# A change to a kernel

A Trainium2 kernel in Tile for eight cores. Each change is traced through the code before it is run; then its result is given, and at the end why.

## The inputs

From the reference program:

~~~python
D_MODEL = 2048
BATCH = 1
SEQ = 256
DEPTH = 1
N_HEADS = 8
HEAD_DIM = 64
ATTN_W = N_HEADS * 2 * HEAD_DIM
Q_BLOCK = 128
CONV_CH = 1024
CONV_WIDTH = 31
NUM_BUCKETS = 32
MAX_DISTANCE = 128
D_FF = 5632
N_IN = 3 * ATTN_W + 2 * CONV_CH + 2 * D_MODEL
NEG_INF = -1e30
kernel_name = "hybrid_diffattn_conformer_conv_gated"
_first_inputs = setup_float32
_narrow_inputs = setup_float32
~~~

The reference program's inputs, by name, type and shape, before any split over the cores:

~~~text
x: bfloat16 [1, 256, 2048]
ffn1_norm_g: bfloat16 [1, 2048]
ffn1_w_gate: bfloat16 [1, 2048, 5632]
ffn1_w_up: bfloat16 [1, 2048, 5632]
ffn1_w_down: bfloat16 [1, 5632, 2048]
mix_norm_g: bfloat16 [1, 2048]
w_in: bfloat16 [1, 2048, 9216]
rel_bias_table: bfloat16 [32, 8]
lambda_q1: bfloat16 [1, 64]
lambda_k1: bfloat16 [1, 64]
lambda_q2: bfloat16 [1, 64]
lambda_k2: bfloat16 [1, 64]
attn_head_norm_g: bfloat16 [1, 128]
w_attn_branch: bfloat16 [1, 1024, 2048]
conv_dw_w: bfloat16 [1, 31, 1024]
conv_dw_b: bfloat16 [1, 1024]
conv_ln_g: bfloat16 [1, 1024]
conv_ln_b: bfloat16 [1, 1024]
w_conv_branch: bfloat16 [1, 1024, 2048]
w_out: bfloat16 [1, 2048, 2048]
ffn2_norm_g: bfloat16 [1, 2048]
ffn2_w_gate: bfloat16 [1, 2048, 5632]
ffn2_w_up: bfloat16 [1, 2048, 5632]
ffn2_w_down: bfloat16 [1, 5632, 2048]
final_norm_g: bfloat16 [2048]
~~~

## The kernel

This version passes the check below.

~~~python
import numpy as np
import ml_dtypes
import concourse.bass as bass
from concourse import mybir
BF = mybir.dt.bfloat16
F32 = mybir.dt.float32
ET = mybir.EngineType
F16 = mybir.dt.float16
I32 = mybir.dt.int32
ACT = mybir.ActivationFunctionType
ALU = mybir.AluOpType
AX = mybir.AxisListType
AXES = ("core_a", "core_b", "hbm")
GROUPS = [list(range(8))]
TOK = 16
def input_shard_spec():
    col = (None, None, AXES)
    row = (None, AXES, None)
    return {
        "ffn1_w_gate": col,
        "ffn1_w_up": col,
        "ffn1_w_down": row,
        "ffn2_w_gate": col,
        "ffn2_w_up": col,
        "ffn2_w_down": row,
        "w_attn_branch": col,
        "w_conv_branch": col,
        "w_out": row,
        "rel_bias_table": (None, AXES),
        "conv_dw_w": col,
        "conv_dw_b": (None, AXES),
        "conv_ln_g": (None, AXES),
        "conv_ln_b": (None, AXES),
    }
def _bucket(n):
    n = np.asarray(n)
    nf = np.maximum(n, 1).astype(np.float32)
    large = 16 + (np.log(nf / np.float32(16)) / np.float32(np.log(8.0)) * np.float32(16)).astype(np.int32)
    return np.where(n < 16, n, np.minimum(large, 31))
def _consts():
    c = np.zeros((128, 416), np.float32)
    c[:, :128] = np.eye(128)
    t = np.arange(128) % TOK
    c[np.arange(128), 128 + t] = 0.25
    c[np.arange(128), 144 + t] = 0.5
    c[np.arange(128), 287 - np.arange(128)] = 1.0
    c[:, 288:] = np.kron(np.eye(TOK), np.ones((8, 8)))
    rel = 255 - np.arange(384)
    onehot = np.zeros((33, 384), np.float32)
    onehot[_bucket(np.maximum(rel, 0)), np.arange(384)] = 1.0
    onehot[:, rel < 0] = 0.0
    onehot[32, rel < 0] = -1e30
    return c.astype(ml_dtypes.bfloat16), onehot.astype(ml_dtypes.bfloat16)
class Kernel:
    def __init__(self, tc, ins, outs):
        self.tc, self.nc, self.ins, self.out = tc, tc.nc, ins, outs[0]
    def load_gu(self, name, piece, W, sg, su):
        nc, ins = self.nc, self.ins
        g = ins[f"{name}_w_gate"][0].rearrange("(c p) f -> p c f", p=128)
        u = ins[f"{name}_w_up"][0].rearrange("(c p) f -> p c f", p=128)
        f0, w = ((0, 384), (384, 320))[piece]
        q = nc.sync
        for kg in range(4):
            t = self.wpool.tile([128, 4, 2 * w], BF, name=f"w{piece}{kg}", tag=f"w{piece}{kg}")
            up = (w, 384) if piece == 0 else (384, 256)
            for c in range(0, 4):
                for step, dst, src in ((sg, slice(0, w), g[:, :, f0 : f0 + w]), (su, slice(up[0], up[0] + up[1]), u[:, :, f0 : f0 + up[1]])):
                    if c % step == 0:
                        q.dma_start(out=t[:, c : c + step, dst], in_=src[:, kg * 4 + c : kg * 4 + c + step, :])
            if piece == 1:
                q.dma_start(out=t[:, :, 320:384], in_=u[:, kg * 4 : kg * 4 + 4, f0 + 256 : f0 + 320])
            W[piece, kg] = t
    def load_down(self, name, w, tiles):
        d = self.ins[f"{name}_w_down"][0]
        for c in range(0, 2048, w):
            for j in range(5):
                self.nc.sync.dma_start(out=tiles[j][:, c : c + w], in_=d[j * 128 : j * 128 + 128, c : c + w])
            self.nc.sync.dma_start(out=self.dtail[0:64, c : c + w], in_=d[640:704, c : c + w])
        return tiles + [self.dtail[:]]
    def out_cols(self, t, kk, i):
        return t.rearrange("f (c k p) -> f k c p", k=2, p=128)[:, kk, 4 * i : 4 * i + 4, :]
    def lhs_gu(self, W, c, j):
        kg, cc = c // 4, c % 4
        if j < 3:
            t = W[0, kg]
            return t[:, cc, j * 128 : (j + 1) * 128], t[:, cc, 384 + j * 128 : 512 + j * 128]
        t = W[1, kg]
        if j < 5:
            o = (j - 3) * 128
            return t[:, cc, o : o + 128], t[:, cc, 384 + o : 512 + o]
        return (t[:, cc, 256:384],)
    def gu_matmul(self, W, j, rhs, n, acc=None, cs=range(16)):
        nc = self.nc
        if acc is None:
            acc = self.acc.tile([128, 2, 256], F32, name="acc", tag="acc")
        for c in cs:
            for i, l in enumerate(self.lhs_gu(W, c, j)):
                nc.tensor.matmul(
                    acc[:, i, 0:n], l, rhs(c), start=(c == 0 and i == 0), stop=(c == 15), skip_group_check=True
                )
        return acc
    def gu_epilogue(self, acc, j, act, lo, n):
        for f in self.gu_steps(acc, j, act, lo, n):
            f()
    def gu_steps(self, acc, j, act, lo, n):
        nc = self.nc
        P = 128 if j < 5 else 64
        G = acc[0:P, 0, 0:n]
        U = acc[:, 1, 0:n] if j < 5 else acc[64:128, 0, 0:n]
        th = self.tmp.tile([128, 256], F32, name="th", tag="f1", bufs=8)
        tm = self.tmp.tile([128, 256], F32, name="tm", tag="f1", bufs=8)
        return (
            lambda: nc.scalar.activation(th[0:P, 0:n], G, ACT.Tanh, scale=0.5),
            lambda: nc.vector.scalar_tensor_tensor(tm[0:P, 0:n], th[0:P, 0:n], 1.0, G, ALU.add, ALU.mult),
            lambda: nc.vector.tensor_tensor(act[0:P, lo : lo + n], tm[0:P, 0:n], U, ALU.mult),
        )
    def down(self, D, acts, h, n, part, mid=None):
        nc = self.nc
        ps = self.mm.tile([128, 512], F32, name="mm", tag="mm")
        for j in range(6):
            if mid and j == mid[0]:
                mid[1]()
            nc.tensor.matmul(ps[:], acts[j][:, h * 128 : (h + 1) * 128], self.out_cols(D[j], n // 2, n % 2), start=(j == 0), stop=(j == 5))
        self.evac(part[:, n * 512 : (n + 1) * 512], ps[:], n)
    def evac(self, out, in_, n):
        if n % 2 == 0:
            self.nc.vector.tensor_copy(out, in_)
        else:
            self.nc.scalar.copy(out, in_)
    def send(self, out, in_, **kw):
        sem = self.cc.sems[self.nsem]
        self.nsem += 1
        inc = self.cc.remote_dma_broadcast_einops(out, in_, remote_sem=sem, **kw)
        self.cc.wait_inc(sem, inc, acquire=[out])
    def a2a(self, part, recv, kk):
        s = slice(kk * 1024, (kk + 1) * 1024)
        self.send(recv[kk][:], part[:, s], rearrange="R (S t) c -> S (R t) c")
    def reduce(self, recv, sel, resid, g, kk, st=None, mid=None):
        nc = self.nc
        if st is None:
            xn = self.res.tile([128, 16, TOK], F32, name="xn", tag="xn")
            xg = self.tmp.tile([128, 16, TOK], F32, name="xg", tag="f1", bufs=8)
            sq = self.tmp.tile([128, 16, TOK], F32, name="sq", tag="f1", bufs=8)
            s1 = self.tmp.tile([128, 2, TOK], F32, name="s1", tag="s1")
            st = xn, s1, xg, sq
        xn, s1, xg, sq = st
        ps = self.sm.tile([128, 8, TOK], F32, name="red", tag="sm")
        for c in range(8):
            nc.tensor.matmul(ps[:, c, :], recv[kk][:, c * 128 : c * 128 + 128], sel, start=True, stop=True, skip_group_check=True)
        s = slice(kk * 8, kk * 8 + 8)
        nc.vector.tensor_tensor(xn[:, s, :], ps[:], resid[:, s, :], ALU.add)
        nc.scalar.activation(sq[:, s, :], xn[:, s, :], ACT.Square)
        gk = g.rearrange("p (c k) -> p k c", k=2)[:, kk, :]
        if mid:
            mid()
        nc.vector.tensor_reduce(s1[:, kk, :], sq[:, s, :].rearrange("p c t -> p t c"), AX.X, ALU.add)
        nc.gpsimd.tensor_tensor(xg[:, s, :], xn[:, s, :], gk.unsqueeze(2).to_broadcast([128, 8, TOK]), ALU.mult)
        return st
    def powm(self, out, in_, scale, eps):
        nc = self.nc
        p = out.shape[0]
        nc.vector.tensor_scalar(out, in_, scale, eps, ALU.mult, ALU.add)
        nc.gpsimd.tensor_tensor(out, out, self.mhalf[0:p, :], ALU.pow)
    def norm_b1(self, s1, eps=1e-6):
        nc = self.nc
        ps = self.sm.tile([TOK, 1], F32, name="ssb", tag="sm")
        for kk in range(2):
            nc.tensor.matmul(ps[:], s1[:, kk, :], self.ones[:, 0:1], start=(kk == 0), stop=(kk == 1))
        r = self.tmp.tile([TOK, 1], F32, name="ry", tag="ry")
        self.powm(r[:], ps[:], 1.0 / 2048, eps)
        return r
    def norm_b2(self, r, xg, hall):
        nc = self.nc
        ps = self.sm.tile([128, TOK], F32, name="ssc", tag="sm")
        nc.tensor.matmul(ps[:], r[:].to_broadcast([TOK, 128]), self.identf[0:TOK, 0:TOK], start=True, stop=True)
        hp = self.pay.tile([128, 16, TOK], F16, name="hp", tag="hp")
        nc.vector.tensor_tensor(hp[:], xg[:], ps[:].unsqueeze(1).to_broadcast([128, 16, TOK]), ALU.mult)
        self.send(hall[:], hp[:].rearrange("p c t -> p (c t)"), repeat="R p f -> S p R f")
    def run(self):
        tc, nc, ins = self.tc, self.nc, self.ins
        cb, oh = _consts()
        d_cb, self.d_oh = nc.inline_tensor(cb, "k_cb"), nc.inline_tensor(oh, "k_oh")
        toep = nc.dram_tensor("toep", [1, 384], BF)
        with (
            tc.sbuf_pool(name="w", bufs=1) as self.wpool,
            tc.sbuf_pool(name="cst", bufs=1) as cst,
            tc.sbuf_pool(name="rx", bufs=1) as rx,
            tc.sbuf_pool(name="tok", bufs=4) as tokp,
            tc.sbuf_pool(name="tmp", bufs=2) as self.tmp,
            tc.sbuf_pool(name="pay", bufs=2) as self.pay,
            tc.sbuf_pool(name="res", bufs=4) as self.res,
            tc.sbuf_pool(name="act", bufs=1) as actp,
            tc.psum_pool(name="acc", bufs=3) as self.acc,
            tc.psum_pool(name="mm", bufs=2) as self.mm,
            tc.psum_pool(name="sm", bufs=3) as self.sm,
        ):
            recv = [[[rx.tile([128, 1024], BF, name=f"rv{s}{h}{k}") for k in range(2)] for h in range(2)] for s in range(2)]
            hall = [[rx.tile([128, 8, 256], F16, name=f"hl{s}{h}") for h in range(2)] for s in range(2)]
            mix = [hall[1][h][:].bitcast(BF).rearrange("p r f -> p (r f)").rearrange("p (i r f) -> p i r f", i=2, r=8) for h in range(2)]
            oall = [mix[h][:, 0, :, :] for h in range(2)]
            uall = [mix[h][:, 1, :, :] for h in range(2)]
            stat = [rx.tile([128, 8, 2], F32, name=f"st{h}") for h in range(2)]
            self.rst = [rx.tile([128, 8], F32, name=f"rst{h}") for h in range(2)]
            recv.append(recv[0])
            hall.append(hall[0])
            shared = [t[:] for s in recv[:2] for h in s for t in h]
            shared += [t[:] for s in hall[:2] for t in s] + [t[:] for t in self.rst + stat]
            self.mhalf = cst.tile([128, 1], F32, name="mhalf")
            nc.gpsimd.memset(self.mhalf[:], -0.5)
            warm = cst.tile([128, 1], F32, name="warm")
            nc.scalar.activation(warm[:], self.mhalf[:], ACT.Tanh)
            xt = [tokp.tile([128, 2048], BF, name="tokt", tag="tokt") for _ in range(2)]
            cbt = cst.tile([128, 416], BF, name="cbt")
            for h in range(2):
                for k in range(2):
                    s = slice(k * 1024, (k + 1) * 1024)
                    nc.sync.dma_start(out=xt[h][:, s], in_=ins["x"][0, h * 128 : (h + 1) * 128, s])
                if h == 0:
                    nc.sync.dma_start(out=cbt[:], in_=d_cb[:, :])
            self.ident = ident = cbt[:, 0:128]
            sel_ffn, sel_out = cbt[:, 128:144], cbt[:, 144:160]
            gnm = ("ffn1_norm_g", "mix_norm_g", "ffn2_norm_g", "final_norm_g")
            self.ones = ones = cst.tile([128, 128], F32, name="ones")
            nc.gpsimd.memset(ones[:], 1.0)
            rows = cst.tile([103, 128], BF, name="rows")
            nc.gpsimd.memset(rows[:], 0.0)
            nc.scalar.dma_start(out=rows[0:16, :], in_=ins["ffn1_norm_g"][0].rearrange("(c p) -> c p", p=128))
            tab = cst.tile([33, 1], BF, name="tab")
            nc.gpsimd.memset(tab[:], 1.0)
            self.identf = cst.tile([128, 128], F32, name="identf")
            self.mask = cst.tile([128, 128], F32, name="mask")
            self.gfT = cst.tile([128, 256], BF, name="gfT")
            self.cbt = cbt
            self.flip = cbt[:, 160:288]
            self.oht = cst.tile([33, 384], BF, name="oht", tag="oht")
            W1 = {}
            self.load_gu("ffn1", 0, W1, 2, 2)
            self.load_gu("ffn1", 1, W1, 4, 4)
            pid = nc.sync.partition_id()
            with tc.collective(replica_groups=GROUPS, shared_outs=shared, sems=32) as self.cc:
                self.nsem = 0
                with tc.manual_schedule(engines={ET.PE}):
                    self.body(xt, ident, W1, pid, recv, hall, oall, uall, stat, actp, cst, tokp, rows,
                              sel_ffn, sel_out, tab, toep)
    def body(self, xt, ident, W1, pid, recv, hall, oall, uall, stat, actp, cst, tokp, rows,
             sel_ffn, sel_out, tab, toep):
        tc, nc, ins = self.tc, self.nc, self.ins
        ones = self.ones
        h0 = self.wpool.tile([128, 16, 256], F16, name="h0", tag="h0wb")
        xh = [tokp.tile([128, 2048], F16, name="xh", tag="tokt") for _ in range(2)]
        ss = [cst.tile([128, 4], F32, name=f"ss{h}") for h in range(2)]
        xr = [cst.tile([128, 1], F32, name=f"xr{h}") for h in range(2)]
        xd = [cst.tile([128, 128], F16, name=f"xd{h}") for h in range(2)]
        g1 = cst.tile([128, 16], F32, name="g1")
        def sq_act(h, a, b, i):
            nc.scalar.activation(xh[h][:, a:b], xt[h][:, a:b], ACT.Square, accum_out=ss[h][:, i : i + 1])
        def x_scale(h, n):
            nc.vector.tensor_reduce(xr[h][:], ss[h][:, 0:n], AX.X, ALU.add)
            self.powm(xr[h][:], xr[h][:], 1.0 / 2048, 1e-6)
            nc.vector.tensor_scalar(xd[h][:], ident, xr[h][:], None, ALU.mult)
        def x_t(h, q):
            ps = (self.mm if q == 3 else self.sm).tile([128, 4, 128], F32, name="xT", tag="mm" if q == 3 else "sm")
            for i in range(4):
                c = q * 4 + i
                nc.tensor.matmul(ps[:, i, :], xt[h][:, c * 128 : c * 128 + 128], xd[h][:], start=True, stop=True, skip_group_check=True)
            dst = h0[:, q * 4 : q * 4 + 4, h * 128 : (h + 1) * 128]
            if q % 2 == 0:
                nc.vector.tensor_tensor(dst, ps[:], g1[:, q * 4 : q * 4 + 4].unsqueeze(2).to_broadcast([128, 4, 128]), ALU.mult)
            else:
                for i in range(4):
                    c = q * 4 + i
                    nc.scalar.mul(h0[:, c, h * 128 : (h + 1) * 128], ps[:, i, :], g1[:, c : c + 1])
        acts = [actp.tile([128, 256], BF, name=f"act{j}") for j in range(6)]
        nc.gpsimd.memset(acts[5][64:128, :], 0.0)
        self.dtail = self.wpool.tile([128, 2048], BF, name="dtail", tag="dtail")
        nc.gpsimd.memset(self.dtail[64:128, :], 0.0)
        accs = [self.acc.tile([128, 2, 256], F32, name="acc", tag="acc") for _ in range(3)]
        def p0(h, kg):
            s = slice(h * 128, h * 128 + 128)
            cj = [(c, j) for c in range(kg * 4, kg * 4 + 4) for j in range(3)]
            if kg == 3:
                cj.sort(key=lambda x: x[1])
            for c, j in cj:
                for i, l in enumerate(self.lhs_gu(W1, c, j)):
                    nc.tensor.matmul(accs[j][:, i, s], l, h0[:, c, s], start=(c == 0 and i == 0 and h == 0), stop=(c == 15), skip_group_check=True)
        with tc.manual_schedule(engines={ET.DVE, ET.Activation, ET.Pool}):
            wu = self.mm.tile([128, 128], F32, name="wu", tag="mm")
            for _ in range(11):
                nc.tensor.matmul(wu[:], ones[:], ones[:], start=True, stop=True)
            for k in range(2):
                a = k * 1024
                sq_act(0, a, a + 512, 2 * k)
                s = slice(a + 512, a + 1024)
                nc.vector.scalar_tensor_tensor(xh[0][:, s], xt[0][:, s], 1.0, xt[0][:, s], ALU.mult, ALU.mult, accum_out=ss[0][:, 2 * k + 1 : 2 * k + 2])
            gp = self.sm.tile([128, 16], BF, name="gp", tag="sm")
            nc.tensor.transpose(gp[:], rows[0:16, :], ident[0:16, 0:16])
            x_scale(0, 4)
            nc.vector.tensor_copy(g1[:], gp[:])
            sq_act(1, 0, 1024, 0)
            sq_act(1, 1024, 2048, 1)
            for q in range(4):
                x_t(0, q)
            x_scale(1, 2)
            p0(0, 0)
            for q in range(4):
                x_t(1, q)
            nc.gpsimd.dma_start(out=self.gfT[:], in_=bass.AP(ins["final_norm_g"], 0, [[0, TOK], [256, 8], [1, 256]]))
            for i, nm in enumerate(("mix_norm_g", "ffn2_norm_g", "final_norm_g")):
                src = ins[nm][0] if nm != "final_norm_g" else ins[nm]
                nc.gpsimd.dma_start(out=rows[16 * i + 16 : 16 * i + 32, :], in_=src.rearrange("(c p) -> c p", p=128))
            nc.gpsimd.dma_start(out=tab[0:32, :], in_=ins["rel_bias_table"][:, :])
            nc.gpsimd.dma_start(out=self.oht[:], in_=self.d_oh[:, :])
            nc.gpsimd.dma_start(out=rows[68:99, :], in_=ins["conv_dw_w"][0])
            for i, nm in enumerate(("conv_dw_b", "conv_ln_g", "conv_ln_b", "attn_head_norm_g")):
                nc.gpsimd.dma_start(out=rows[64 + i : 65 + i, :], in_=ins[nm][0:1, :])
            for i, nm in enumerate(("lambda_q1", "lambda_k1", "lambda_q2", "lambda_k2")):
                nc.gpsimd.dma_start(out=rows[99 + i : 100 + i, 0:64], in_=ins[nm][0:1, :])
        nc.gpsimd.tensor_copy(self.identf[:], ident)
        nc.gpsimd.tensor_copy(self.mask[:], self.cbt[:, 288:416])
        xs = [tokp.tile([TOK, 2048], BF, name="xs", tag="tokt") for _ in range(2)]
        for h in range(2):
            nc.sync.dma_start(out=xs[h][:], in_=ins["x"][0, bass.ds(pid * TOK + h * 128, TOK), :])
        p0(1, 0)
        for kg in range(1, 4):
            for h in range(2):
                p0(h, kg)
        for j in range(3):
            self.gu_epilogue(accs[j], j, acts[j], 0, 256)
        d1t = self.wpool.tile([128, 5, 2048], BF, name="wd", tag="wd")
        D1 = self.load_down("ffn1", 1024, [d1t[:, j, :] for j in range(5)])
        win = {}
        wv = ins["w_in"][0].rearrange("(c p) f -> p c f", p=128)
        offs = (("q", 0, 128), ("k", 1024, 128), ("b", 4096, 128), ("a", 3072, 128), ("v", 2048, 128), ("ga", 5120, 256), ("gc", 7168, 256))
        for nm, base, w in offs:
            t = self.wpool.tile([128, 16, w], BF, name=f"win_{nm}", tag=f"win_{nm}")
            n = 2
            for c in range(0, 16, n):
                nc.sync.dma_start(out=t[:, c : c + n, :], in_=wv[:, c : c + n, bass.ds(pid * w + base, w)])
            win[nm] = t
        def gu1(h, j, acc=None):
            a = self.gu_matmul(W1, j, lambda c: h0[:, c, h * 128 : (h + 1) * 128], 128, acc)
            self.gu_epilogue(a, j, acts[j], h * 128, 128)
        def d1(h, n, part, mid=None):
            self.down(D1, acts, h, n, part, mid)
            if n % 2 == 1:
                self.a2a(part, recv[0][h], n // 2)
        def pos(c):
            return c % 2 * 8 + c // 2
        gu1(0, 3, self.mm.tile([128, 2, 256], F32, name="acc", tag="mm"))
        P = self.params(ident, rows, tab, toep, cst)
        gu1(0, 4, self.mm.tile([128, 2, 256], F32, name="acc", tag="mm"))
        P["lam"]()
        gu1(0, 5)
        x0 = [self.res.tile([128, 256], F32, name="x0", tag="xn") for _ in range(2)]
        xp = self.sm.tile([128, 2, 16, TOK], F32, name="xp", tag="sm")
        for h in range(2):
            for c in range(16):
                lhs = xs[h][:, c * 128 : c * 128 + 128]
                nc.tensor.matmul(xp[:, h, pos(c), :], lhs, ident[0:TOK, 0:TOK], start=True, stop=True, skip_group_check=True)
        for h in range(2):
            nc.vector.tensor_copy(x0[h][:], xp[:, h, :, :].rearrange("p c t -> p (c t)"))
        resid = [x0[h][:].rearrange("p (c t) -> p c t", t=TOK) for h in range(2)]
        gu1(1, 3)
        partA = tokp.tile([128, 2048], BF, name="tokt", tag="tokt")
        for n in range(4):
            d1(0, n, partA)
        gmix, g2, conv_b, half_ln, gho, diag, nlam, ubuf, brev = (
            P[k] for k in ("gmix", "g2", "conv_b", "half_ln", "gho", "diag", "nlam", "ubuf", "brev")
        )
        st = {}
        region = tc.manual_schedule(engines={ET.DVE, ET.Activation, ET.Pool})
        region.__enter__()
        partB = tokp.tile([128, 2048], BF, name="tokt", tag="tokt")
        gu1(1, 4)
        r = self.reduce(recv[0][0], sel_ffn, resid[0], gmix, 0)
        acc5 = self.gu_matmul(W1, 5, lambda c: h0[:, c, 128:256], 128)
        steps = self.gu_steps(acc5, 5, acts[5], 128, 128)
        steps[0]()
        wb = self.wpool.tile([128, 2, 8, 256], BF, name="wb", tag="h0wb")
        for i, nm in enumerate(("w_attn_branch", "w_conv_branch")):
            for q in range(0, 8, 2):
                nc.sync.dma_start(out=wb[:, i, q : q + 2, :], in_=ins[nm][0][q * 128 : q * 128 + 256, :].rearrange("(q p) f -> p q f", p=128))
        x1a, s1, xg, _ = self.reduce(recv[0][0], sel_ffn, resid[0], gmix, 1, r, mid=steps[1])
        steps[2]()
        d1(1, 0, partB, (5, lambda: st.update(rA=self.norm_b1(s1))))
        d1(1, 1, partB, (4, lambda: self.norm_b2(st["rA"], xg, hall[0][0])))
        for n in range(2, 4):
            d1(1, n, partB)
        W2 = {}
        wo = self.wpool.tile([128, 2, 2048], BF, name="wo", tag="wd")
        for j in range(2):
            for c in range(0, 2048, 512):
                nc.sync.dma_start(out=wo[:, j, c : c + 512], in_=ins["w_out"][0][j * 128 : j * 128 + 128, c : c + 512])
        self.load_gu("ffn2", 0, W2, 1, 1)
        self.load_gu("ffn2", 1, W2, 1, 2)
        kT = cst.tile([128, 256], F16, name="kT")
        vS = cst.tile([128, 2, 128], BF, name="vS")
        qT = [cst.tile([128, 2, 128], F16, name=f"qT{h}") for h in range(2)]
        for h in range(2):
            nc.gpsimd.memset(qT[h][:], 0.0)
        gt = [cst.tile([128, 4, 128], BF, name=f"gt{h}") for h in range(2)]
        def in_cols(h, ps, nm, o=0, cs=range(16)):
            for c in cs:
                nc.tensor.matmul(ps, win[nm][:, c, o : o + 128], hall[0][h][:, :, pos(c) * 16 : pos(c) * 16 + 16], start=(c == 0), stop=(c == 15), skip_group_check=True)
        def in_q(h):
            st["qk", h] = self.mm.tile([128, 2, 128], F32, name="qk", tag="mm")
            in_cols(h, st["qk", h][:, 0, :], "q")
        def in_k(h):
            in_cols(h, st["qk", h][:, 1, :], "k")
        def evac_qk(h):
            ps = st["qk", h]
            for m in range(2):
                d = slice(64 * m, 64 * m + 64)
                nc.vector.tensor_scalar(qT[h][d, m, :], ps[d, 0, :], 0.125, None, ALU.mult)
            nc.scalar.copy(kT[:, h * 128 : h * 128 + 128], ps[:, 1, :])
        def in_b(h):
            st["ab", h] = self.mm.tile([128, 2, 128], F32, name="ab", tag="mm")
            in_cols(h, st["ab", h][:, 0, :], "b")
        def in_a(h):
            ps = st["ab", h]
            in_cols(h, ps[:, 1, :], "a")
            tb = self.tmp.tile([128, 128], F32, name="tb", tag="f2", bufs=6)
            st["tb", h] = tb
            nc.scalar.activation(tb[:], ps[:, 0, :], ACT.Tanh, scale=0.5)
        def glu(h):
            nc.vector.scalar_tensor_tensor(ubuf[:, 32 + h * 128 : 160 + h * 128], st["tb", h][:], 1.0, st["ab", h][:, 1, :], ALU.add, ALU.mult)
        def in_v(h):
            ps = self.sm.tile([128, 128], F32, name="v", tag="sm")
            in_cols(h, ps[:], "v")
            vT = self.tmp.tile([128, 128], BF, name="vT", tag="vT")
            nc.scalar.copy(vT[:], ps[:])
            st["vT", h] = vT
        def v_t(h):
            ps = self.sm.tile([128, 128], BF, name="vt", tag="sm")
            nc.tensor.transpose(ps[:], st["vT", h][:], ident)
            nc.vector.tensor_copy(vS[:, h, :], ps[:])
        gps, brs = {}, {}
        def gates(h, i, cs=range(16)):
            if i == 0:
                gps[h] = self.acc.tile([128, 4, 128], F32, name="gat", tag="acc")
            in_cols(h, gps[h][:, i, :], "ga" if i < 2 else "gc", (i % 2) * 128, cs)
            if i == 3:
                nc.scalar.activation(gt[h][:], gps[h][:], ACT.Tanh, scale=0.5)
        def scores(h):
            nk = 128 * (h + 1)
            ps = self.acc.tile([128, 2, 256], F32, name="sc", tag="acc")
            for m in range(2):
                nc.tensor.matmul(ps[:, m, 0:nk], qT[h][:, m, :], kT[:, 0:nk], start=(m == 0), stop=False, skip_group_check=True)
            for m in range(2):
                nc.tensor.matmul(ps[:, m, 0:nk], self.flip, brev[:, 256 - nk : 256], start=False, stop=True, skip_group_check=True)
            st["sc", h] = ps
        def soft1(h):
            nk, ps = 128 * (h + 1), st["sc", h]
            s = self.tmp.tile([128, 2, 256], F32, name="s", tag="s", bufs=1)
            nm = self.tmp.tile([128, 2], F32, name="nm", tag="nm")
            nc.vector.tensor_reduce(nm[:], ps[:, :, 0:nk], AX.X, ALU.max, negate=True)
            sm = self.tmp.tile([128, 2], F32, name="smx", tag="smx")
            for m in range(2):
                nc.scalar.activation(s[:, m, 0:nk], ps[:, m, 0:nk], ACT.Exp, bias=nm[:, m : m + 1], accum_out=sm[:, m : m + 1])
            st["s", h] = s, sm
        def soft2(h):
            nk, (s, sm) = 128 * (h + 1), st["s", h]
            rc = self.tmp.tile([128, 2], F32, name="rc", tag="rc")
            nc.vector.reciprocal(rc[:], sm[:])
            nc.vector.tensor_tensor(rc[:, 1:2], rc[:, 1:2], nlam[:], ALU.mult)
            st["rc", h] = rc
            nc.scalar.mul(s[:, 0, 0:nk], s[:, 0, 0:nk], rc[:, 0:1])
        def soft3(h):
            nk, (s, sm), rc = 128 * (h + 1), st["s", h], st["rc", h]
            a = self.tmp.tile([128, 256], BF, name="a", tag="a")
            nc.vector.scalar_tensor_tensor(a[:, 0:nk], s[:, 1, 0:nk], rc[:, 1:2], s[:, 0, 0:nk], ALU.mult, ALU.add)
            st["a", h] = a
        def attn_t(h):
            ps = self.sm.tile([128, 2, 128], BF, name="aT", tag="sm")
            for b in range(h + 1):
                nc.tensor.transpose(ps[:, b, :], st["a", h][:, b * 128 : b * 128 + 128], ident)
            aT = self.tmp.tile([128, 2, 128], BF, name="aTs", tag="aTs")
            nc.vector.tensor_copy(aT[:, 0 : h + 1, :], ps[:, 0 : h + 1, :])
            st["aT", h] = aT
        def attn_pv(h):
            ps = self.sm.tile([128, 128], F32, name="oT", tag="sm")
            for b in range(h + 1):
                nc.tensor.matmul(ps[:], st["aT", h][:, b, :], vS[:, b, :], start=(b == 0), stop=(b == h))
            sq = self.tmp.tile([128, 128], F32, name="osq", tag="f2", bufs=6)
            so = self.tmp.tile([128, 1], F32, name="so", tag="so")
            nc.scalar.activation(sq[:], ps[:], ACT.Square, accum_out=so[:])
            self.powm(so[:], so[:], 1.0 / 128, 1e-5)
            st["so", h] = so, ps
        def attn_on(h):
            so, ps = st["so", h]
            on = self.tmp.tile([128, 128], BF, name="on", tag="on")
            nc.vector.tensor_scalar(on[:], ps[:], so[:], None, ALU.mult)
            st["o", h] = on
        def attn_n(h):
            ps = self.sm.tile([128, 128], BF, name="oss", tag="sm")
            nc.tensor.transpose(ps[:], st["o", h][:], ident)
            op = self.pay.tile([128, 128], BF, name="op", tag="op")
            nc.vector.tensor_scalar(op[:], ps[:], gho[:], None, ALU.mult)
            self.send(oall[h], op[:], repeat="R p f -> S p R f")
        def conv(h, taps):
            if 0 in taps:
                st["cv", h] = self.mm.tile([128, 128], F32, name="cv", tag="mm")
            for t in taps:
                o = 2 + h * 128 + t
                nc.tensor.matmul(st["cv", h][:], diag[:, t, :], ubuf[:, o : o + 128], start=(t == 0), stop=(t == 30), skip_group_check=True)
        def conv_y(h):
            ps = st["cv", h]
            y = self.tmp.tile([128, 2, 128], F32, name="y", tag="f1", bufs=8)
            nc.vector.tensor_scalar(y[:, 0, :], ps[:], conv_b, None, ALU.add)
            nc.scalar.activation(y[:, 1, :], ps[:], ACT.Square, bias=conv_b)
            st["y", h] = y
        def conv_stat(h):
            ps = self.sm.tile([128, 2], F32, name="cs", tag="sm")
            for i in range(2):
                nc.tensor.matmul(ps[:, i : i + 1], st["y", h][:, i, :], ones[:, 0:1], start=True, stop=True, skip_group_check=True)
            row = self.pay.tile([128, 2], F32, name="row", tag="row")
            nc.vector.tensor_scalar(row[:], ps[:], 1.0 / 1024, None, ALU.mult)
            self.send(stat[h][:], row[:], repeat="R p f -> S p R f")
        def ln1a(h):
            mv = self.tmp.tile([128, 2], F32, name="mv", tag="mv")
            v = self.tmp.tile([128, 1], F32, name="vv", tag="vv")
            nc.vector.tensor_reduce(mv[:], stat[h][:].rearrange("p r f -> p f r"), AX.X, ALU.add)
            nc.vector.scalar_tensor_tensor(v[:], mv[:, 0:1], mv[:, 0:1], mv[:, 1:2], ALU.mult, ALU.subtract)
            nc.vector.tensor_scalar(v[:], v[:], 0.0, -1.0, ALU.min, ALU.mult)
            self.powm(v[:], v[:], 1.0, 1e-5)
            st["mv", h] = mv, v
        def ln2(h):
            ps = self.sm.tile([128, 2, 128], F32, name="cl", tag="sm")
            mv, v = st["mv", h]
            for i, col in enumerate((mv[:, 0:1], v[:])):
                nc.tensor.matmul(ps[:, i, :], col.to_broadcast([128, 128]), self.identf[:], start=True, stop=True, skip_group_check=True)
            z = self.tmp.tile([128, 128], F32, name="z", tag="f2", bufs=6)
            nc.vector.tensor_tensor(z[:], st["y", h][:, 0, :], ps[:, 0, :], ALU.subtract)
            t = self.tmp.tile([128, 128], F32, name="t", tag="f2", bufs=6)
            nc.vector.scalar_tensor_tensor(z[:], z[:], half_ln[:, 0:1], ps[:, 1, :], ALU.mult, ALU.mult)
            nc.scalar.activation(t[:], z[:], ACT.Tanh, bias=half_ln[:, 1:2])
            st["z", h] = z, t
        def ln3(h):
            z, t = st["z", h]
            nc.vector.tensor_scalar(z[:], z[:], half_ln[:, 1:2], None, ALU.add)
            up = self.pay.tile([128, 128], BF, name="up", tag="up")
            nc.vector.scalar_tensor_tensor(up[:], t[:], 1.0, z[:], ALU.add, ALU.mult)
            self.send(uall[h], up[:], repeat="R p f -> S p R f")
        def branch(h, j, i):
            if (h, j) not in brs:
                brs[h, j] = self.mm.tile([128, 2, 128], F32, name="br", tag="mm")
            ps = brs[h, j]
            src = oall[h] if i == 0 else uall[h]
            for r in range(8):
                nc.tensor.matmul(ps[:, i, :], wb[:, i, r, j * 128 : j * 128 + 128], src[:, r, :], start=(r == 0), stop=(r == 7), skip_group_check=True)
        def branch_m(h, j):
            ps = brs[h, j]
            if j == 0:
                st["mg", h] = self.pay.tile([128, 2, 128], BF, name="mg", tag="mg")
            m = self.tmp.tile([128, 2, 128], F32, name="m", tag="f1", bufs=8)
            g = gt[h][:].rearrange("p (i j) t -> p j i t", j=2)[:, j, :, :]
            nc.vector.scalar_tensor_tensor(m[:], g, 1.0, ps[:], ALU.add, ALU.mult)
            nc.vector.tensor_tensor(st["mg", h][:, j, :], m[:, 0, :], m[:, 1, :], ALU.add)
        def outp(h, kks, part, pools):
            ps = {(kk, i): pools[kk][i].tile([128, 512], F32, name="mm", tag="mm" if pools[kk][i] is self.mm else "acc") for kk in kks for i in range(2)}
            def mms(kk, j):
                for i in range(2):
                    nc.tensor.matmul(ps[kk, i][:], st["mg", h][:, j, :], self.out_cols(wo[:, j, :], kk, i), start=(j == 0), stop=(j == 1))
            for kk in kks:
                mms(kk, 0)
            for kk in kks:
                mms(kk, 1)
                for i in range(2):
                    self.evac(part[:, (2 * kk + i) * 512 : (2 * kk + i) * 512 + 512], ps[kk, i][:], i)
                self.a2a(part, recv[1][h], kk)
        in_q(0)
        in_k(0)
        evac_qk(0)
        r = self.reduce(recv[0][1], sel_ffn, resid[1], gmix, 0)
        in_b(0)
        scores(0)
        soft1(0)
        x1b, s1, xg, _ = self.reduce(recv[0][1], sel_ffn, resid[1], gmix, 1, r)
        in_a(0)
        soft2(0)
        glu(0)
        soft3(0)
        in_v(0)
        r = self.norm_b1(s1)
        conv(0, range(0, 17))
        self.norm_b2(r, xg, hall[0][1])
        conv(0, range(17, 31))
        attn_t(0)
        v_t(0)
        conv_y(0)
        gates(0, 0)
        conv_stat(0)
        attn_pv(0)
        gates(0, 1)
        attn_on(0)
        in_b(1)
        attn_n(0)
        in_a(1)
        ln1a(0)
        glu(1)
        in_q(1)
        ln2(0)
        ln3(0)
        conv(1, range(31))
        conv_y(1)
        in_k(1)
        conv_stat(1)
        evac_qk(1)
        gates(0, 2)
        gates(0, 3)
        scores(1)
        soft1(1)
        ln1a(1)
        branch(0, 0, 0)
        branch(0, 0, 1)
        soft2(1)
        branch_m(0, 0)
        in_v(1)
        soft3(1)
        branch(0, 1, 0)
        branch(0, 1, 1)
        branch_m(0, 1)
        v_t(1)
        ln2(1)
        partA = tokp.tile([128, 2048], BF, name="tokt", tag="tokt")
        pools = (self.acc, self.acc), (self.mm, self.mm)
        outp(0, (0,), partA, pools)
        attn_t(1)
        outp(0, (1,), partA, pools)
        ln3(1)
        gates(1, 0)
        attn_pv(1)
        attn_on(1)
        gates(1, 1)
        r = self.reduce(recv[1][0], sel_out, x1a, g2, 0)
        gates(1, 2, range(0, 8))
        x2a, s1, xg, _ = self.reduce(recv[1][0], sel_out, x1a, g2, 1, r)
        gates(1, 2, range(8, 16))
        attn_n(1)
        branch(1, 0, 1)
        r = self.norm_b1(s1)
        gates(1, 3)
        self.norm_b2(r, xg, hall[1][0])
        branch(1, 1, 1)
        branch(1, 0, 0)
        branch_m(1, 0)
        branch(1, 1, 0)
        branch_m(1, 1)
        partB = tokp.tile([128, 2048], BF, name="tokt", tag="tokt")
        outp(1, (0, 1), partB, ((self.acc, self.acc), (self.acc, self.mm)))
        d2t = [self.wpool.tile([128, 2048], BF, name=f"d2_{nm}", tag=f"win_{nm}") for nm in "qkbav"]
        D2 = self.load_down("ffn2", 512, [t[:] for t in d2t])
        def gu2(h, j):
            a = self.gu_matmul(W2, j, lambda c: hall[1][h][:, :, pos(c) * 16 : pos(c) * 16 + 16], 128)
            self.gu_epilogue(a, j, acts[j], h * 128, 128)
        def d2(h, n, part):
            if h == 1 and n == 3:
                for i in range(2):
                    ps = self.sm.tile([128, 256], F32, name="mm", tag="sm")
                    for j in range(6):
                        w = self.out_cols(D2[j], 1, 1)[:, 2 * i : 2 * i + 2, :]
                        nc.tensor.matmul(ps[:], acts[j][:, 128:256], w, start=(j == 0), stop=(j == 5))
                    self.evac(part[:, 1536 + i * 256 : 1792 + i * 256], ps[:], i)
            else:
                self.down(D2, acts, h, n, part)
            if h == 1 and n >= 2:
                o = (n - 2) * 512
                self.send(recv[2][h][1][:, o : o + 512], part[:, 1024 + o : 1536 + o], rearrange="R (S t) c -> S (R t) c")
            elif n % 2 == 1:
                self.a2a(part, recv[2][h], n // 2)
        def gu2h(j, cs, acc=None):
            return self.gu_matmul(W2, j, lambda c: hall[1][0][:, :, pos(c) * 16 : pos(c) * 16 + 16], 128, acc, cs)
        gu2(0, 0)
        gu2(0, 1)
        r = self.reduce(recv[1][1], sel_out, x1b, g2, 0)
        a = gu2h(2, range(0, 8))
        x2b, s1, xg, _ = self.reduce(recv[1][1], sel_out, x1b, g2, 1, r)
        gu2h(2, range(8, 16), a)
        self.gu_epilogue(a, 2, acts[2], 0, 128)
        a = gu2h(3, range(0, 8))
        r = self.norm_b1(s1)
        gu2h(3, range(8, 16), a)
        self.norm_b2(r, xg, hall[1][1])
        self.gu_epilogue(a, 3, acts[3], 0, 128)
        gu2(0, 4)
        gu2(0, 5)
        gu2(1, 0)
        gu2(1, 1)
        partA = tokp.tile([128, 2048], BF, name="tokt", tag="tokt")
        for n in range(4):
            d2(0, n, partA)
        partB = tokp.tile([128, 2048], BF, name="tokt", tag="tokt")
        fx = self.final_add(recv[2][0][0], sel_ffn, x2a, 0)
        gu2(1, 2)
        ss = self.final_x(fx, hall[2][0], 0)
        fx = self.final_add(recv[2][0][1], sel_ffn, x2a, 1)
        gu2(1, 3)
        self.final_x(fx, hall[2][0], 1, ss)
        gu2(1, 4)
        self.final_r(ss, self.rst[0])
        gu2(1, 5)
        d2(1, 0, partB)
        self.final_out(hall[2][0], self.rst[0], 0, tokp)
        for n in range(1, 4):
            d2(1, n, partB)
        fx = self.final_add(recv[2][1][0], sel_ffn, x2b, 0)
        ss = self.final_x(fx, hall[2][1], 0)
        fx = self.final_add(recv[2][1][1], sel_ffn, x2b, 1)
        self.final_x(fx, hall[2][1], 1, ss)
        self.final_r(ss, self.rst[1])
        self.final_out(hall[2][1], self.rst[1], 1, tokp)
        region.__exit__(None, None, None)
    def params(self, ident, rows, tab, toep, cst):
        nc, ones = self.nc, self.ones
        bp = self.sm.tile([1, 384], F32, name="bp", tag="sm")
        nc.tensor.matmul(bp[:], tab[:], self.oht[:], start=True, stop=True)
        brow = cst.tile([1, 384], BF, name="brow")
        nc.vector.tensor_copy(brow[:], bp[:])
        nc.gpsimd.dma_start(out=toep[:, :], in_=brow[:])
        brev = cst.tile([128, 256], BF, name="brev", tag="oht")
        nc.gpsimd.dma_start(out=brev[:], in_=bass.AP(toep, 0, [[1, 128], [1, 256]]))
        cp = self.sm.tile([128, 103], BF, name="cp", tag="sm")
        nc.tensor.transpose(cp[:], rows[:], ident[0:103, 0:103])
        vec = cst.tile([128, 103], F32, name="vec")
        nc.vector.tensor_copy(vec[:], cp[:])
        half_ln = cst.tile([128, 2], F32, name="half_ln")
        nc.vector.tensor_scalar(half_ln[:], vec[:, 65:67], 0.5, None, ALU.mult)
        gho = cst.tile([128, 1], F32, name="gho")
        nc.vector.tensor_scalar(gho[:], vec[:, 67:68], 0.8, None, ALU.mult)
        diag = cst.tile([128, 31, 128], BF, name="diag")
        for t in range(31):
            nc.gpsimd.tensor_scalar(diag[:, t, :], ident, vec[:, 68 + t : 69 + t], 0.5, ALU.mult, ALU.mult)
        lp = cst.tile([64, 2], F32, name="lp")
        for i in range(2):
            nc.vector.tensor_tensor(lp[:, i : i + 1], vec[0:64, 99 + 2 * i : 100 + 2 * i], vec[0:64, 100 + 2 * i : 101 + 2 * i], ALU.mult)
        nlam = cst.tile([128, 1], F32, name="nlam")
        def lam():
            ps = self.sm.tile([128, 2], F32, name="lam", tag="sm")
            nc.tensor.matmul(ps[:], ones[0:64, :], lp[:], start=True, stop=True)
            ls = cst.tile([128, 2], F32, name="ls")
            nc.scalar.activation(ls[:], ps[:], ACT.Exp)
            nc.vector.scalar_tensor_tensor(nlam[:], ls[:, 1:2], -0.2, ls[:, 0:1], ALU.add, ALU.subtract)
        ubuf = cst.tile([128, 32 + 256], BF, name="ubuf")
        nc.gpsimd.memset(ubuf[:, 0:32], 0.0)
        return dict(gmix=vec[:, 16:32], g2=vec[:, 32:48], conv_b=vec[:, 64:65], half_ln=half_ln,
                    gho=gho, diag=diag, nlam=nlam, ubuf=ubuf, brev=brev, lam=lam)
    def final_add(self, recv, sel, resid, kk):
        nc = self.nc
        ps = self.sm.tile([128, 8, TOK], F32, name="red", tag="sm")
        for c in range(8):
            nc.tensor.matmul(ps[:, c, :], recv[:, c * 128 : c * 128 + 128], sel, start=True, stop=True, skip_group_check=True)
        fx = self.pay.tile([128, TOK, 8], BF, name="fx", tag="fx")
        nc.vector.tensor_tensor(fx[:].rearrange("p t c -> p c t"), ps[:], resid[:, kk * 8 : kk * 8 + 8, :], ALU.add)
        return fx
    def final_x(self, fx, recv, kk, ss=None):
        nc = self.nc
        if ss is None:
            ss = self.tmp.tile([128, 2], F32, name="fss", tag="fss")
        ps = self.sm.tile([128, 128], BF, name="fT", tag="sm")
        nc.tensor.transpose(ps[:], fx[:].rearrange("p t c -> p (t c)"), self.ident)
        sq = self.tmp.tile([128, 128], F32, name="fsq", tag="f2", bufs=6)
        nc.scalar.activation(sq[:], ps[:], ACT.Square, accum_out=ss[:, kk : kk + 1])
        fp = self.pay.tile([128, 128], BF, name="fp", tag="fp")
        nc.vector.tensor_tensor(fp[:], ps[:], self.gfT[:, kk * 128 : kk * 128 + 128], ALU.mult)
        out = recv[:].bitcast(BF).rearrange("p r (k f) -> p r k f", k=2)[:, :, kk, :]
        self.send(out, fp[:], repeat="R p f -> S p R f")
        return ss
    def final_r(self, ss, rst):
        nc = self.nc
        ps = self.sm.tile([128, 1], F32, name="fr", tag="sm")
        for kk in range(2):
            nc.tensor.matmul(ps[:], self.mask[:], ss[:, kk : kk + 1], start=(kk == 0), stop=(kk == 1))
        rr = self.pay.tile([128, 1], F32, name="rr", tag="rr")
        self.powm(rr[:], ps[:], 1.0 / 2048, 1e-6)
        self.send(rst[:], rr[:], repeat="R p f -> S p (R f)")
    def final_out(self, recv, rst, h, tokp):
        nc = self.nc
        src = recv[:].bitcast(BF)
        ob = tokp.tile([128, 8, 256], BF, name="ob", tag="tokt")
        dst = self.out[0, h * 128 : (h + 1) * 128, :].rearrange("(r t) (c f) -> (t c) r f", t=TOK, c=8)
        for a, b in ((0, 2), (2, 5), (5, 8)):
            for k in range(a, b):
                o, x, m = ob[:, k, :], src[:, k, :], rst[:, k : k + 1]
                if k in (3, 6):
                    nc.scalar.mul(o, x, m)
                elif k in (4, 7):
                    nc.gpsimd.tensor_scalar(o, x, m, 1.0, ALU.mult, ALU.mult)
                else:
                    nc.vector.tensor_scalar(o, x, m, None, ALU.mult)
            nc.sync.dma_start(out=dst[:, a:b, :], in_=ob[:, a:b, :])
def kernel(tc, ins, outs):
    Kernel(tc, ins, outs).run()
~~~

## The check

Each version is built for the chip and then run in the instruction-level simulator with its race detector on. The run must end, and the outputs must be finite and agree with the reference within bounds. A version can fail by a data race, a semaphore race, a deadlock, NaN or inf, wrong values, a read of memory that it has not written, or a refusal by the build. The simulator fills memory that was never written with NaN and refuses most reads of bytes that still belong to an earlier tile. Tile gives a tile its slot at its first write; tiles of one tag take their slots in the order in which the code first writes them, while other ready work may be reordered; a deadlock over slots is found when the kernel is built.

## Change 1, to the kernel above

~~~diff
--- before.py
+++ after.py
@@ -67,9 +67,10 @@
                 for step, dst, src in ((sg, slice(0, w), g[:, :, f0 : f0 + w]), (su, slice(up[0], up[0] + up[1]), u[:, :, f0 : f0 + up[1]])):
                     if c % step == 0:
                         q.dma_start(out=t[:, c : c + step, dst], in_=src[:, kg * 4 + c : kg * 4 + c + step, :])
-            if piece == 1:
-                q.dma_start(out=t[:, :, 320:384], in_=u[:, kg * 4 : kg * 4 + 4, f0 + 256 : f0 + 320])
             W[piece, kg] = t
+        if piece == 1:
+            for kg in range(4):
+                q.dma_start(out=W[1, kg][:, :, 320:384], in_=u[:, kg * 4 : kg * 4 + 4, f0 + 256 : f0 + 320])
     def load_down(self, name, w, tiles):
         d = self.ins[f"{name}_w_down"][0]
         for c in range(0, 2048, w):
@@ -628,26 +629,27 @@
         attn_t(1)
         outp(0, (1,), partA, pools)
         ln3(1)
-        gates(1, 0)
+        gates(1, 0, range(0, 8))
         attn_pv(1)
+        gates(1, 0, range(8, 16))
+        gates(1, 1)
         attn_on(1)
-        gates(1, 1)
         r = self.reduce(recv[1][0], sel_out, x1a, g2, 0)
+        attn_n(1)
         gates(1, 2, range(0, 8))
         x2a, s1, xg, _ = self.reduce(recv[1][0], sel_out, x1a, g2, 1, r)
         gates(1, 2, range(8, 16))
-        attn_n(1)
         branch(1, 0, 1)
         r = self.norm_b1(s1)
         gates(1, 3)
         self.norm_b2(r, xg, hall[1][0])
-        branch(1, 1, 1)
         branch(1, 0, 0)
         branch_m(1, 0)
+        branch(1, 1, 1)
         branch(1, 1, 0)
         branch_m(1, 1)
         partB = tokp.tile([128, 2048], BF, name="tokt", tag="tokt")
-        outp(1, (0, 1), partB, ((self.acc, self.acc), (self.acc, self.mm)))
+        outp(1, (0, 1), partB, ((self.mm, self.acc), (self.acc, self.acc)))
         d2t = [self.wpool.tile([128, 2048], BF, name=f"d2_{nm}", tag=f"win_{nm}") for nm in "qkbav"]
         D2 = self.load_down("ffn2", 512, [t[:] for t in d2t])
         def gu2(h, j):
@@ -660,10 +662,14 @@
                     for j in range(6):
                         w = self.out_cols(D2[j], 1, 1)[:, 2 * i : 2 * i + 2, :]
                         nc.tensor.matmul(ps[:], acts[j][:, 128:256], w, start=(j == 0), stop=(j == 5))
-                    self.evac(part[:, 1536 + i * 256 : 1792 + i * 256], ps[:], i)
+                    o = 512 + i * 256
+                    self.evac(part[:, 1024 + o : 1280 + o], ps[:], i)
+                    self.send(recv[2][1][1][:, o : o + 256], part[:, 1024 + o : 1280 + o], rearrange="R (S t) c -> S (R t) c")
             else:
                 self.down(D2, acts, h, n, part)
-            if h == 1 and n >= 2:
+            if h == 1 and n == 3:
+                pass
+            elif h == 1 and n == 2:
                 o = (n - 2) * 512
                 self.send(recv[2][h][1][:, o : o + 512], part[:, 1024 + o : 1536 + o], rearrange="R (S t) c -> S (R t) c")
             elif n % 2 == 1:
~~~

### Trace

1. The diff, hunk by hunk.
- `load_gu`: the piece-1 tail DMA into columns 320:384 leaves the `kg` loop and gets its own loop after it, through `W[1, kg]`.
- Half-1 middle section: `gates(1, 0)` is split into `range(0, 8)` and `range(8, 16)` around `attn_pv(1)`; `gates(1, 1)` goes before `attn_on(1)`; `attn_n(1)` goes between the two reduces. Touches tags `acc` and `sm`.
- Branches: `branch(1, 1, 1)` now follows `branch_m(1, 0)`. Touches tag `mm`.
- `outp(1, ...)`: the pools become (mm, acc), (acc, acc).
- `d2` with h=1, n=3: two sends of 256 columns in place of one of 512. Touches `recv[2][1][1]` and the semaphore count.

2. `load_gu`. Does the tail reach the right tile and columns? `W[piece, kg] = t` runs in the loop, so for piece 1 the keys (1,0) to (1,3) exist before the second loop. The tile is [128, 4, 640]: gate fills 0:320, up fills 384:640, the tail fills 320:384. The source slice `kg * 4 : kg * 4 + 4` is the same as before. For piece 0 the new block is skipped. `lhs_gu` reads `t[:, cc, 256:384]` only at j=5, and Tile orders that read after the tail DMA. Nothing wrong here.

3. The split of `gates(1, 0)`. What does the helper do when called twice with i=0? The lines are
`if i == 0:` / `gps[h] = self.acc.tile([128, 4, 128], F32, name="gat", tag="acc")`
`in_cols(h, gps[h][:, i, :], ..., cs)`.
The first call makes a tile, call it T1, and issues c=0..7 into columns 0:128, with `start=(c == 0)` true at c=0. The second call has i=0 again, so it makes another tile, T2, and rebinds `gps[1]`. The passing code splits only `gates(1, 2, ...)`, where i=2 does not enter the `if`; that split keeps its tile. This one does not.

4. What goes into T2? The second call issues c=8..15 into `T2[:, 0, :]`. `start=(c == 0)` is false for all eight, and c=15 has stop=True. So the first write to T2, the one that gives it its slot, is a matmul without the start flag. T1's sum over c=0..7 is never read by anything: the only reader is `nc.scalar.activation(gt[h][:], gps[h][:], ACT.Tanh, scale=0.5)` at i=3, and `gps[1]` is T2 by then.

5. What does the c=8 matmul meet in T2's bank? The Trainium skill's PSUM page states that a matmul without first_mm adds where the written bit is set and overwrites where it is clear. So the bits of columns 0:128 decide. The `acc` tag has 3 slots, each one bank of 512 fp32. The tag's order before T2 is sc(0), gat(0), sc(1), two tiles of `outp(0, (0,), ...)`, T1. T2 may take the bank of any released tile:
- after sc(1): nk=256, and m=0,1 write 2×256 columns, all bits set;
- after an outp tile: `ps[kk, i][:]` writes all 512, all bits set;
- after gat(0): four times 128 columns, all set;
- after T1: c=0's start clears the bank, then columns 0:128 are set.
In every case the bits of columns 0:128 are set on all four quadrants, since each output spans 128 partitions. No later start comes in between: the first start in T2 is that of `gates(1, 1)` at c=0, which is issued after c=15 of i=0.

6. So c=8 adds onto the bytes an earlier tile left: scores, an output partial or T1's half sum. That add is a read of bytes T2 has never written. Could T2 land on T1's bank and so continue the sum by luck? The bytes would still belong to T1, an earlier tile, and the other slots had been released earlier, so it is not the natural choice. The simulator follows the written bits and refuses a read of bytes that belong to an earlier tile, so the accumulate is caught at c=8. If the accumulate were not treated as a checked read, ga columns 0:128 of half 1 would be finite and wrong, through `gt[1]` and `branch_m(1, 0)` into the output.

7. Does anything stop earlier, at the build? T1 is written and not read; its accessors end at c=7, so it can be released. Three slots cover T1, T2 and one more, and no holder waits on later code: sc(1) was read by `soft1(1)`, and the outp tiles were evacuated before. No deadlock here.

8. `attn_n(1)` moved up. `st["o", 1]` is written by `attn_on(1)`, which still precedes it. On `sm` (3 slots) the order is oT, red, oss, red; oT is released by `attn_on(1)` before the first red, and each red is read by the add in its own reduce. The in-order engines meet no cycle.

9. Branch order and `outp(1)`. On `mm` (2 slots): br(1,0), br(1,1), then one outp tile. br(1,0)'s slot is freed by `branch_m(1, 0)`, which is issued before `branch_m(1, 1)` and before outp. On `acc`, three outp tiles need T2 and the others released; T2's reader is the Tanh in `gates(1, 3)`, earlier in the code. The tag choice `pools[kk][i] is self.mm` matches the new tuple. `branch(1, 0, 0)` waits on `oall[1]` from every core's `attn_n(1)`, which precedes it in all programs.

10. `d2` tail. For i=0, o=512 and for i=1, o=768; evac writes 1536:1792 and 1792:2048, as before. The sends fill `recv[2][1][1][:, 512:768]` and `[:, 768:1024]`, disjoint, and n=2 fills 0:512. Together they cover what `final_add` reads. n=1 still goes to `a2a`. Semaphores: d1 4, h norms 2, attention 2, stats 2, ln3 2, outp 4, norms 2, d2 6 (was 5), final_x 4, final_r 2: 30, within `sems=32`.

11. Weighing. The one fault is certain on every schedule: the second `gates(1, 0, range(8, 16))` allocates a fresh tile and accumulates into it without a start, over set bits left by an earlier tile. It is met at c=8, well before any output comparison. The forecast is a refused read of another tile's data, with wrong finite values as the alternative.

Verdict before the run: it reads memory that it has not written, or goes out of bounds (chance of passing: 2 in 100).

### Result

The version read memory that it had not written, or went out of bounds.

~~~text
concourse.bass_interp.WorkerFailure: Worker process crashed during simulation: 1 (exit code 1), 2 (exit code 1), 3 (exit code 1), 4 (exit code 1), 5 (exit code 1), 6 (exit code 1), 7 (exit code 1)
Worker 1 raised RuntimeError: Attempt to read data for psum tensor gat_1687 (id: 69) accessed memory that's potentially conflicting with
- mm_1640 (line 561, id: 62)
~~~

## Trying a fix

Steps 3 to 6 found this fault. On worker 1, `gat_1687` (id 69) is likely their T2, and `mm_1640` (line 561, id 62) likely an outp tile that held the bank before. The repair must keep the first call's tile; the allocation guard is the one place that decides it.

~~~diff
--- before.py
+++ after.py
@@ -438,5 +438,5 @@
         gps, brs = {}, {}
         def gates(h, i, cs=range(16)):
-            if i == 0:
+            if i == 0 and 0 in cs:
                 gps[h] = self.acc.tile([128, 4, 128], F32, name="gat", tag="acc")
             in_cols(h, gps[h][:, i, :], "ga" if i < 2 else "gc", (i % 2) * 128, cs)
~~~

The second slice now finds the tile of the first, so c=8 to 15 add onto bytes written by c=0 to 7, and the start flag at c=0 has set those bits afresh. Unsplit calls contain 0 and allocate as before. One tile fewer eases the `acc` tag. The remaining risk is a fault hidden until now in the moved `attn_n(1)`, the new outp pools or the two 256-column sends; the recount gives 30 semaphores of 32, so it looks small. Chance of passing: 90 in 100.

The patched version passed the check.

The run confirms that the half-1 gate sum is whole once both calls share one tile; it proves none of the moved calls, new pools or split sends alone, and the patched version was not run on a chip. The patch cures the fault, adds no order and gives up no part of the change. The tile could also be handed over by the caller, as `gu2h` does with `acc`.

## Why change 1 failed

The Trainium skill's PSUM page gives the deciding rule: a matmul without first_mm adds where the written bit is set, so it reads old data. In the passing kernel only `gates(1, 2, ...)` was split, and i=2 skips the allocation.

A chip would be harmed as well (not run): ga columns 0:128 of half 1 would lose c=0 to 7 and gain leftovers where the bits are set.

The trace in hindsight. Steps 3 to 6 decided it. One line of step 5 is false: it has all of gat(0)'s bits set. Each `gates` call for h=0 starts again at c=0, and by the same PSUM page that start clears the whole bank's bits, so gat(0) leaves only columns 384:512 set. Step 5's "In every case" and step 11's "on every schedule" go too far with it: on that bank c=8 would have overwritten. The message names an `mm` tile; the `acc` tiles of that name come from `outp(0, (0,), partA, pools)`, which sets all 512 columns' bits, so the forecast stands.

The recounts hold: 8 matmuls without start, 3 `acc` slots, and 30 sends against 32 semaphores (29 before). Step 6's view that the fresh tile would not land on the first half's bank rested on a guess about slot choice; the message agrees with it. The result also settles step 6's alternative: the accumulate is checked as a read. Step 7's closing of a deadlock fits too, since simulation began. The patched version's pass agrees with steps 2 and 8 to 10 on the tail loads, moved calls, pools and split sends, taken together.

To carry over. When an accumulation loop is split into two calls of a helper, check whether the helper allocates its PSUM tile on the argument that both calls share, and whether the matmul with `start` lands in the same tile as those that continue it.
